# A change to a kernel

A Trainium2 kernel in raw Bass for eight cores. Each change is traced through the code before it is run; then its result is given, and at the end why.

## The inputs

From the reference program:

~~~python
D_MODEL = 1024
BATCH = 1
SEQ = 1024
DEPTH = 1
CHUNK = 64
N_MIXERS = 2
N_FOX = (DEPTH + N_MIXERS - 1) // N_MIXERS
N_S5 = DEPTH // N_MIXERS
FOX_HEADS = 16
FOX_HEAD_DIM = 64
FOX_WIDTH = FOX_HEADS * FOX_HEAD_DIM
Q_BLOCK = 128
FORGET_BIAS_INIT = 2.0
S5_WIDTH = D_MODEL
S5_GROUP = 16
S5_GROUPS = S5_WIDTH // S5_GROUP
S5_STATE = 64
DT_MIN = 1e-3
DT_MAX = 1e-1
PLE_DIM = 256
RMS_EPS = 1e-6
NEG_INF = -1e30
kernel_name = "fox_s5_interleaved_sandwich_ple"
~~~

The reference program's inputs, by name, type and shape, before any split over the cores:

~~~text
x: float32 [1, 1024, 1024]
p: float32 [1, 1, 1024, 256]
ln_pre: float32 [1, 1024]
ln_post: float32 [1, 1024]
fox_w_in: float32 [1, 1024, 4112]
fox_b_f: float32 [1, 16]
fox_w_out: float32 [1, 1024, 1024]
s5_w_in: float32 [0, 1024, 2048]
s5_lambda_re: float32 [0, 64, 64]
s5_lambda_im: float32 [0, 64, 64]
s5_log_dt: float32 [0, 64]
s5_b_re: float32 [0, 64, 64, 16]
s5_b_im: float32 [0, 64, 64, 16]
s5_c_re: float32 [0, 64, 16, 64]
s5_c_im: float32 [0, 64, 16, 64]
s5_d: float32 [0, 1024]
s5_w_glu: float32 [0, 1024, 1024]
s5_b_glu: float32 [0, 1024]
s5_w_out: float32 [0, 1024, 1024]
ple_w_proj: float32 [1, 256, 1024]
ple_w_gate: float32 [1, 1024, 1024]
ple_b_gate: float32 [1, 1024]
~~~

## The kernel

This version passes the check below. Parts that the changes do not touch are left out, as marked.

~~~python
from contextlib import ExitStack
import numpy as np
import concourse.bass as bass
from concourse import mybir
from concourse.alu_op_type import AluOpType as ALU
F32 = mybir.dt.float32
F32R = mybir.dt.float32r
ACT = mybir.ActivationFunctionType
CORES = 8
P = 128
D = 1024
T = 1024
KT = D // P
TT = T // P
HEADS = 16
HD = 64
PAIRS = HEADS // 2
OWN = P // CORES
PLE = 256
PK = PLE // P
EPS = 1e-6
NEG = -1e30
BIG = 3e38
HALF = 512
SCALE = HD ** -0.5
MMS = 3
S_HALF = (0, 0, 1)
M_HALF = (0, 1, 0)
CHUNK_HEADS = (5, 5, 6)
HEAD_AT = (0, 5, 10)
CHUNKS = len(CHUNK_HEADS)
CHUNK_W = [n * HD + (HEADS if c == 0 else 0) for c, n in enumerate(CHUNK_HEADS)]
FIRST_COLS, LATER_COLS = slice(0, CHUNK_W[0]), slice(CHUNK_W[0], 2 * CHUNK_W[0])
FIRST_PARTS = (slice(0, 2 * P), slice(2 * P, 4 * P), slice(4 * P, T))
WARM_UP = (8, 4)
FIRST_AT = tuple(part.start // P for part in FIRST_PARTS)
HEAD_X = KT + FIRST_PARTS[0].stop
HEAD_W = HEAD_X + CHUNK_W[0]
X_PARTS = [FIRST_PARTS] + [(slice(0, HALF), slice(HALF, T))] * 3 + [(slice(0, T),)] * (KT - 4)
STAGES = 4
BLOCK = 32
ROW_AT = 2 * (TT + 1)
KK = KT // 2
EARLY_END = KK + 1
UNITS = ([("V", c, i) for c in range(CHUNKS) for i in range(KK)]
# ... lines 46 to 50 left out
UNIT = {u: n for n, u in enumerate(UNITS)}
FIRST_K = UNIT["K", 1, 0]
def unit_width(u):
    kind, c, _ = UNITS[u]
    return 2 * CHUNK_W[c] if kind == "V" else D
FIRST_Q = UNIT["Q", 0, 0]
SPLIT_AT = (["A", "B", "kt1", "pt", "vs"] * len(UNITS))[:FIRST_K]
SPLIT_AT += ["A", "B", "xqt", "A", "w01", "B", "vc0", "A", "B", "vc1", "A", "vc2", "B", "kt0", "x0", "x1", "x3", "er"]
SPLIT_AT += [f"x{n}" for n in range(4, KT)] + ["A", "kt1", "w01"]
RAW_AT = [u % 3 if u < FIRST_Q else (0, 1, 2, "lp", "cb")[(u - FIRST_Q) % 5] if u < FIRST_K else 2 if u == FIRST_K
          else "in " + SPLIT_AT[u] for u in range(len(UNITS))]
def prior(places, u):
    before = [w for w in range(u) if places[w] == places[u]]
    return before[-1] if before else None
LO_DVE = [(kind == "V" and n < 2) or (u < FIRST_K and kind in "QZK" and u % 3 != 0)
          or (kind, n, i) in (("G", 0, 3), *(("G", 1, k) for k in range(KK))) for u, (kind, n, i) in enumerate(UNITS)]
def valid(kt):
    return P - OWN * kt
EARLY_KEYS = HALF // P
EARLY_AT = [sum(valid(j) for j in range(k)) for k in range(EARLY_KEYS + 1)]
EARLY_W = EARLY_AT[-1]
LATE_Q = valid(EARLY_KEYS)
STEPS = 3
LATE = 2
TURN_SEQ = (0, LATE, 1)
SB, A_BANK, B_BANK = 0, 7, 3
TB = [4] * (HEADS - 1) + [2]
LATE_TB = 5
OB = [6] * (HEADS - 1) + [0]
OT = 6
Q_BANK, Z_BANK = (2, 4), (5, 6)
Y_BANK, E_BANK, G_BANK, X1_BANK = (7, 1), (2, 3), (0, 4, 7), (5, 6, 1, 4)
P_TILE = 2
FINISH = (slice(0, HALF), slice(HALF, HALF + HALF // 2), slice(HALF + HALF // 2, D))
FILL = ([("K", p, h, k) for p in range(PAIRS) for h in range(2) for k in range(KT)]
        + [("Y", 0, h, k) for h in range(2) for k in range(KT - 2)])
LEAD = 4
def order():
    out, at = [], 0
    def fill(n):
        nonlocal at
        for f in FILL[at:at + n]:
            out.append(("fill", *f))
            if f[0] == "K" and f[3] == KT - 1:
                out.append(("k_drain", f[1], f[2]))
        at += n
    def split(*units):
        out.extend(("split", UNIT[u]) for u in units)
    def load(*units):
        out.extend(("load", UNIT[u]) for u in units)
    split(*(("Q", 1, i) for i in range(KK)))
    out += [("group", "Q", 0, k) for k in range(KT)] + [("q_drain", 0)]
    split(*(("Z", 0, i) for i in range(KK)))
    out += [("group", "Q", 1, k) for k in range(KT)] + [("q_drain", 1)]
    split(("K", 0, 0), *(("Z", 1, i) for i in range(KK)))
# ... lines 106 to 155 left out
    split(("Y", 0, 3))
    out += [("logits", pr), ("v_split", h1)]
    split(("Y", 1, 3))
    out += [("p_hi",), ("p_lo",)]
    split(("G", 0, 0))
    out += [("reduce", pr, j) for j in range(STEPS)] + [("top", pr)] + [("exp", pr, j) for j in TURN_SEQ]
    out += [("o_sum", h0 - 1), ("gate", h0 - 1)]
    fill(4)
    out += [("gate_turn", pr - 1), ("gate_split", pr - 1)]
    for j in TURN_SEQ:
        out += [("turn", pr, j), ("turn_split", pr, j)]
    fill(2)
    out += [("weigh", h0), ("fold", h0), ("sums", pr), ("weigh", h1), ("fold", h1)]
    split(("E", 0, 0), ("G", 0, 1))
    fill(1)
    out += [("o_sum", h0), ("gate", h0), ("o_sum", h1), ("gate", h1), ("bias_split",)]
    out += [("root_table",)]
    fill(1)
    out += [("fill", "Y", 0, 0, KT - 2), ("gate_turn", pr), ("gate_split", pr)]
    split(("G", 0, 2))
    out += [("fill", "Y", 0, 1, KT - 2)] + [("fill", "Y", 0, n, KT - 1) for n in range(2)]
    out += [("post_norm",), ("hi", UNIT["G", 0, 3])] + [("fill", "E", 0, n, k) for k in range(PK) for n in range(2)]
    out += [("x1_sum", 0), ("x1_turn", 0), ("x1_sum", 1), ("x1_turn", 1), ("y_late",), ("gate_bias",)]
    out += [("x1_split", 0), ("x1_sum", 2), ("x1_split", 1), ("x1_sum", 3), ("hi", UNIT["G", 1, 0]), ("lo", UNIT["G", 0, 3])]
    out += [("group", "G", 0, k) for k in range(2)] + [("x1_turn", 2), ("x1_turn", 3), ("x1_split", 2), ("x1_split", 3)]
    out += [("lo", UNIT["G", 1, 0])] + [("group", "G", 0, k) for k in range(2, KT)]
    split(*(("G", 1, i) for i in range(1, KK)))
    out += [("g_bias",)]
    out += [("sigmoid_table",), ("finish", 0)]
    for part in (1, 2):
        out += [("group", "G", part, k) for k in range(KT)] + [("finish", part)]
    return out
ORDER = order()
def build(nc, first, x_t, x_n, xq, xq_t, p_t, mask, w_units, f_bias, g_post, b_gate, scratch, rstd_row, out):
    with ExitStack() as ctx:
        def sb(name, shape, dt):
            return ctx.enter_context(nc.sbuf_tensor(name, shape, dt))
        def sem(name):
            return ctx.enter_context(nc.semaphore(name))
        vs = sb("vs", [P, 2, TT, 2, HD], F32R)
        qt = sb("qt", [P, 2, PAIRS, P], F32R)
        mask_sb = sb("mask_sb", [P, T], F32)
        pt = sb("pt", [P, 2 * D + 2 * P], F32R)
        sz = sb("sz", [P, D], F32)
        kw = sb("kw", [P, HALF], F32)
        ident = sb("ident", [P, P], F32)
        fold_ident = sb("fold_ident", [P, HD], F32)
        ones = sb("ones", [P, P], F32)
# ... lines 204 to 209 left out
        ycol = sb("ycol", [P, 7], F32)
# ... lines 211 to 216 left out
        def shared(name, shape):
            with nc.sbuf_tensor(name, shape, F32) as first:
                pass
            return first, sb(name + "_split", shape, F32R)
# ... lines 221 to 223 left out
        xqt_raw, xqt = shared("xqt", [P, 2, KT, P])
# ... lines 225 to 229 left out
        ps = ctx.enter_context(nc.psum_tensor("ps", [P, 8, HALF], F32))
        def f32(ap):
            return ap.bitcast(F32)
        def half(n):
            return slice(n * HALF, (n + 1) * HALF)
        def halves(ap):
            return ap[:, 0], ap[:, 1]
        def v_cols(pr):
            return v_w[:, :, pr * P:(pr + 1) * P]
# ... lines 239 to 250 left out
        def w_split(u, h):
            ap = split_place[SPLIT_AT[u]][h]
            return ap if len(ap.shape) == 3 else ap[:, 0:unit_width(u)]
        def w_cols(u, h, at, n):
            ap = split_place[SPLIT_AT[u]][h]
            return ap[:, at // P:(at + n) // P] if len(ap.shape) == 3 else ap[:, at:at + n]
        def w_raw(u):
            return raw_place[RAW_AT[u]][:, 0:unit_width(u)] if RAW_AT[u] in raw_place else place_raw[SPLIT_AT[u]]
# ... lines 259 to 269 left out
        x1, yg, work = v[:, 2], v[:, 3], v[:, 4]
# ... lines 271 to 292 left out
        (k_ready, x_free, k_whole, k_hi, k_lo, cb_masked, logits_ready, logits_set, probs_set, turned, pt_hi, pt_lo) = map(sem, (
            "k_ready", "x_free", "k_whole", "k_hi", "k_lo", "cb_masked", "logits_ready", "logits_set", "probs_set", "turned",
            "pt_hi", "pt_lo"))
        (q_blocked, top_set, sum_set) = map(sem, ("q_blocked", "top_set", "sum_set"))
        (vs_hi, vs_lo, pv_done, folded, rinv_set, o_summed, oz_set, oz_turned, oz_hi, oz_lo) = map(sem, (
            "vs_hi", "vs_lo", "pv_done", "folded", "rinv_set", "o_summed", "oz_set", "oz_turned", "oz_hi", "oz_lo"))
# ... lines 299 to 303 left out
        def lo_done(u):
            return (w_lo_dve if LO_DVE[u] else w_lo_pool), sum(LO_DVE[w] == LO_DVE[u] for w in range(u + 1))
        def loaded(u):
            return w_in[RAW_AT[u]], 16 * sum(RAW_AT[w] == RAW_AT[u] for w in range(u + 1))
        def turn_count(pr, j):
            return STEPS * pr + TURN_SEQ.index(j) + 1
        def x_pieces(k, i):
            return sum(len(parts) for parts in X_PARTS[1:k]) + i + 1
        def used(u):
            kind, n, i = UNITS[u]
            if kind == "K":
                return k_ready, 2 * n + 2
            if kind == "E" and n == PK - 1:
                return ple_ready, 2
            if kind != "E" and i == KK - 1:
                return (v_ready, (n + 1) * TT) if kind == "V" else ({"Q": q_ready, "Z": z_ready, "Y": y_ready, "G": g_ready}[kind], n + 1)
            inner = [w for w in range(u + 1) if UNITS[w][0] == "E" and UNITS[w][1] < PK - 1
                     or UNITS[w][0] not in "KE" and UNITS[w][2] < KK - 1]
            return w_used, len(inner)
        @block.sync
        def _(sp):
# ... lines 325 to 350 left out
            def x_tile_free(k):
                sp.wait_ge(*((x_free, k + 1) if k < KT - 1 else (k_ready, 2 * PAIRS)))
            def load_unit(u):
                before = prior(RAW_AT, u)
                if RAW_AT[u] not in raw_place:
                    place_free(u)
                elif before is not None:
                    sp.wait_ge(*lo_done(before))
                elif RAW_AT[u] in ("lp", "cb"):
                    sp.wait_ge(gate_dve, 6)
                raw, unit = w_raw(u), w_units[u, 0:P * unit_width(u)].rearrange("(p n) -> p n", p=P)
                if len(raw.shape) == 3:
                    unit = unit.rearrange("p (t n) -> p t n", t=TT)
                sp.dma_start(raw, unit).then_inc(w_in[RAW_AT[u]], 16)
            def load_bias(pr):
                for r in range(2):
                    if pr:
                        sp.wait_ge(logits_set, STEPS * (pr - 1) + r + 1)
                    sp.dma_start(cb_part[r], scratch[2 * pr + r:2 * pr + r + 1, half(0)].to_broadcast([P, HALF])).then_inc(cb_in[r], 16)
                if pr:
                    sp.wait_ge(logits_set, STEPS * pr)
                else:
                    sp.wait_ge(*lo_done(max(u for u in range(FIRST_K) if RAW_AT[u] == "cb")))
                for r in range(2):
                    sp.dma_start(cb_part[LATE][side[r]], scratch[2 * pr + r:2 * pr + r + 1, half(1)].to_broadcast([LATE_Q, HALF])
                                 ).then_inc(cb_in[LATE], 16)
            def load_rows(t):
                if t >= STAGES:
                    sp.wait_ge(squares, t - STAGES + 1)
                sp.dma_start(x_rows[t % STAGES], x_n[t]).then_inc(row_in[t % STAGES], 16)
            def load_piece(k, part, landed):
                sp.dma_start(v[:, k, part], x_t[k, P * part.start:P * part.stop].rearrange("(p n) -> p n", p=P)).then_inc(landed, 16)
# ... lines 383 to 422 left out
            for what, *a in ORDER:
# ... lines 424 to 435 left out
                if what == "late_load" and a[0] == "norm":
                    sp.wait_ge(logits_set, STEPS * PAIRS - 1)
                    sp.dma_start(g_post_b, g_post.to_broadcast([P, D])).then_inc(g_post_in, 16)
                    sp.wait_ge(logits_set, STEPS * PAIRS)
                    sp.dma_start(b_first, b_gate[:, half(0)].to_broadcast([P, HALF])).then_inc(b_in, 16)
            for n, part in enumerate(FINISH):
# ... lines 442 to 445 left out
        def _(pool):
            tt = nc.gpsimd.tensor_tensor
            def split_lo(u):
                if not LO_DVE[u]:
                    pool.wait_ge(w_hi, u + 1)
                    tt(w_split(u, 1), w_raw(u), f32(w_split(u, 0)), ALU.subtract).then_inc(w_lo_pool, 1)
            nc.gpsimd.memset(ident[:], 0.0).then_inc(zeros_set, 1)
            nc.gpsimd.memset(fold_ident[:], 0.0).then_inc(zeros_set, 1)
            nc.gpsimd.memset(f32(pt[:, 2 * D:]), 0.0).then_inc(zeros_set, 1)
            nc.gpsimd.memset(ones[:], 1.0).then_inc(const_set, 1)
            pool.wait_ge(zeros_set, 2)
            nc.gpsimd.affine_select(out=ident[:], in_=ident[:], compare_op=ALU.not_equal, fill=1.0, base=0,
                                    pattern=[[-1, P]], channel_multiplier=1).then_inc(const_set, 1)
            for r in range(2):
                pool.wait_ge(const_set, r + 2)
                nc.gpsimd.affine_select(out=fold_ident[:], in_=fold_ident[:], compare_op=ALU.not_equal, fill=1.0,
                                        base=-HD * r, pattern=[[-1, HD]], channel_multiplier=1).then_inc(const_set, 1)
            for u in range(FIRST_Q + KK):
                split_lo(u)
            for what, *a in ORDER:
                if what in ("split", "lo"):
                    split_lo(a[0])
                elif what == "mask":
                    pr, j = a
                    if pr == 0 and j == 0:
                        pool.wait_ge(mask_in, 16)
                    pool.wait_ge(cb_in[j], (32 if j == LATE else 16) * (pr + 1))
                    tt(cb_part[j], cb_part[j], mask_sb[:, half(j // LATE)], ALU.add).then_inc(cb_masked, 1)
                elif what == "p_lo":
                    pool.wait_ge(p_hi, 1)
                    tt(p_sp[1], p_raw, f32(p_sp[0]), ALU.subtract).then_inc(p_lo, 1)
                elif what == "v_split":
                    h = a[0]
                    pool.wait_ge(vs_hi, h + 1)
                    tt(vs[:, h % 2, :, 1, :], v[:, :, h * HD:(h + 1) * HD], f32(vs[:, h % 2, :, 0, :]),
                       ALU.subtract).then_inc(vs_lo, 1)
        @block.tensor
        def _(pe):
# ... lines 484 to 536 left out
            def group(kind, n, h, k):
# ... lines 538 to 542 left out
                pe.wait_ge(*lo_done(u))
                if kind == "Q" and first:
                    if h == 0:
                        pe.wait_ge(xqt_lo, 1)
                        pe.wait_ge(v_used_act, (CHUNKS - 1) * TT // 2 + Q_BANK[0] // 2 + 1)
                    else:
                        pe.wait_ge(v_used_dve, CHUNKS * TT // 2)
                        pe.wait_ge(v_used_act, CHUNKS * TT // 2)
                if kind == "K" and first and n:
                    pe.wait_ge(k_lo, 2 * n - 1 + h)
                if kind == "Y" and first:
                    if h == 0:
                        pe.wait_ge(k_lo, 2 * PAIRS - 1)
                    else:
                        pe.wait_ge(logits_set, STEPS * PAIRS - 1)
                if kind == "Y":
                    pe.wait_ge(oz_lo, k + 1)
                if kind == "E" and first:
                    pe.wait_ge(p_lo, 1)
                    pe.wait_ge(pt_lo, STEPS * PAIRS)
                if kind == "G":
                    pe.wait_ge(x1_lo, k // 2 + 1)
                for e in range(MMS):
                    s, m = S_HALF[e], M_HALF[e]
                    if kind == "K":
                        lhs, rhs = w_split(u, s)[:, k * P:(k + 1) * P], (xh, xl)[m][:, k, half(h)]
                    elif kind == "E":
                        lhs, rhs = p_sp[s][:, k], w_split(u, m)[:, half(h)]
                    else:
                        part = FINISH[h] if kind == "G" else slice(0, HALF)
                        n_cols = part.stop - part.start
                        lhs, rhs = (qt if kind == "Y" else xqt)[:, s, k], w_cols(u, m, k % 2 * HALF + part.start % HALF, n_cols)
                    to = ps[:, bank, 0:n_cols if kind in "QZYG" else HALF]
                    if len(rhs.shape) == 3:
                        to = to.rearrange("p (t n) -> p t n", n=P)
                    i = mm(to, lhs, rhs, start=(first and e == 0 and (kind != "G" or h < 2)), stop=(last and e == MMS - 1))
                ready = {"K": k_ready, "Y": y_ready, "E": ple_ready, "Q": q_ready, "Z": z_ready, "G": g_ready}[kind]
                if last:
                    i.then_inc(ready, 1)
                elif kind == "K" and n == PAIRS - 1 and h == 1:
                    i.then_inc(x_free, 1)
                elif h == 1 if kind == "E" else kind != "K" and k % 2 == 1 and h < 2:
                    i.then_inc(w_used, 1)
            for what, *a in ORDER:
# ... lines 587 to 596 left out
                elif what == "logits":
# ... lines 598 to 602 left out
                    if pr:
                        pe.wait_ge(logits_set, STEPS * pr)
                    for e in range(MMS):
                        for r in range(2):
# ... lines 607 to 617 left out
                elif what == "turn":
# ... lines 619 to 622 left out
                    elif j == LATE:
                        pe.wait_ge(pt_lo, STEPS * pr)
                    elif pr == PAIRS - 1 and j == 1:
                        pe.wait_ge(logits_set, STEPS * PAIRS)
                    else:
                        pe.wait_ge(pt_lo, STEPS * pr + j)
                    for key in range(EARLY_KEYS):
                        keys = slice(key * P, (key + 1) * P)
# ... lines 631 to 636 left out
                elif what == "weigh":
                    h = a[0]
                    pr, r = divmod(h, 2)
                    pe.wait_ge(pt_lo, STEPS * pr + 2 + r)
                    pe.wait_ge(vs_lo, h + 1)
                    if h == HEADS - 1:
                        pe.wait_ge(logits_set, STEPS * PAIRS)
                    elif h % 2:
                        pe.wait_ge(oz_set, h)
                    elif h:
                        pe.wait_ge(oz_lo, h // 2)
                    for key in range(TT):
                        if key < EARLY_KEYS:
# ... lines 650 to 652 left out
                            probs = pt_late[:, :, at:at + valid(key)]
                        m = mm(ps[:, OB[h], 0:2 * P].rearrange("p (h q) -> p h q", h=2)[:, :, 0:valid(key)],
                               vs[:, h % 2, key].rearrange("p h d -> p (h d)"), probs, start=(key == 0), stop=(key == TT - 1))
                    m.then_inc(pv_done, 1)
                elif what == "o_sum":
                    h = a[0]
                    pe.wait_ge(folded, h + 1)
                    at = 2 * P + h % 2 * HD
                    mm(ps[:, OB[h], at:at + HD], o_fold[:, h % 2], fold_ident[:], start=True, stop=True).then_inc(o_summed, 1)
                elif what == "gate_turn":
                    pr = a[0]
                    pe.wait_ge(oz_set, 2 * pr + 2)
                    turn(ps[:, OT, 3 * P:4 * P], oz[:], ident[:]).then_inc(oz_turned, 1)
                elif what == "gate_bias":
                    pe.wait_ge(bias_lo, 1)
                    pe.wait_ge(y_scaled, 1)
                    for row in (b_hi, b_lo):
                        mm(ps[:, G_BANK[2], 0:2 * P], one_row, row, start=(row is b_hi), stop=False)
                elif what == "x1_turn":
                    n = a[0]
                    pe.wait_ge(x1_set, n + 1)
                    pe.wait_ge(*((oz_lo, PAIRS), (oz_lo, PAIRS), (y_scaled, 2), (pt_lo, STEPS * PAIRS))[n])
                    for i in range(2):
                        m = turn(ps[:, X1_BANK[n], i * P:(i + 1) * P], x1[:, (2 * n + i) * P:(2 * n + i + 1) * P], ident[:])
                    m.then_inc(x1_turned, 1)
        @block.scalar
        def _(act):
            A = nc.scalar.activation
            def split_hi(u):
                act.wait_ge(*loaded(u))
                if u <= FIRST_K and prior(SPLIT_AT, u) is not None:
                    act.wait_ge(*used(prior(SPLIT_AT, u)))
                A(w_split(u, 0), w_raw(u), ACT.Copy).then_inc(w_hi, 1)
            def load_table(func):
                A(idle[:], ones[:, 0:1], func)
            act.wait_ge(const_set, 1)
            load_table(ACT.Sqrt)
            act.wait_ge(first_in, 16)
            A(xh[:, 0, FIRST_PARTS[0]], x0_first, ACT.Copy, scale=g_pre_sb[:, 0:1]).then_inc(x0_hi, 1)
            for part, landed in zip(FIRST_PARTS[1:], x0_in):
                act.wait_ge(landed, 16)
                A(xh[:, 0, part], v[:, 0, part], ACT.Copy, scale=g_pre_sb[:, 0:1]).then_inc(x0_hi, 1)
            act.wait_ge(*loaded(0))
            A(w_split(0, 0)[:, LATER_COLS], w_raw(0)[:, LATER_COLS], ACT.Copy).then_inc(w_hi, 1)
            for k in range(1, KT):
                for part, landed in zip(X_PARTS[k], x_in[k]):
                    act.wait_ge(landed, 16)
                    A(xh[:, k, part], v[:, k, part], ACT.Copy, scale=g_pre_sb[:, k:k + 1]).then_inc(x_hi, 1)
                if k % 2 == 0:
                    split_hi(k // 2)
            def square_rows(t):
                act.wait_ge(row_in[t % STAGES], 16 * (t // STAGES + 1))
                A(x_rows[t % STAGES], x_rows[t % STAGES], ACT.Square, accum_out=col[:, 0, t:t + 1]).then_inc(squares, 1)
# ... lines 706 to 709 left out
            for c in range(CHUNKS):
# ... lines 711 to 716 left out
                for t in range(0, TT, 2):
                    act.wait_ge(v_ready, c * TT + t + 1)
                    scale = col[:, 2, t:t + 1] if c else 1.0
                    if c == 0:
                        A(fl[:, t, :], ps[:, t, w:w + HEADS], ACT.Copy)
                    A(v[:, t, at:at + w], ps[:, t, 0:w], ACT.Copy, scale=scale).then_inc(v_used_act, 1)
                if c == 0:
                    for u in range(EARLY_END, 2 * KK):
# ... lines 725 to 729 left out
                    act.wait_ge(xq_scaled, 1)
                    A(xqt[:, 0].rearrange("p k n -> p (k n)"), xq_raw[:], ACT.Copy).then_inc(xqt_hi, 1)
                    act.wait_ge(col_dve, 1)
                    A(col[:, 3], col[:, 1], ACT.Sqrt).then_inc(col_act, 1)
                    load_table(ACT.Exp)
                if c == 1:
# ... lines 736 to 738 left out
                    act.wait_ge(gate_act, 1)
                    A(gate_work[3], gate_work[2], ACT.Ln, bias=1.0).then_inc(gate_act, 1)
            for what, *a in ORDER:
                if what in ("split", "hi"):
                    split_hi(a[0])
                elif what == "q_drain":
# ... lines 745 to 747 left out
                    act.wait_ge(q_ready, n + 1)
                    A(q_nat[:, half(n)], ps[:, Q_BANK[n]], ACT.Copy, scale=col[:, 2, TT:TT + 1]).then_inc(q_copied, 1)
                elif what == "q_split":
                    for n in range(2):
                        act.wait_ge(q_turned, n + 1)
                        A(qt[:, 0, 4 * n:4 * n + 4].rearrange("p i q -> p (i q)"), ps[:, n], ACT.Copy).then_inc(qt_hi, 1)
                elif what == "z_gate":
                    n = a[0]
                    act.wait_ge(z_ready, n + 1)
                    A(sz[:, half(n)], ps[:, Z_BANK[n]], ACT.Sigmoid, scale=col[:, 2, TT:TT + 1]).then_inc(z_sig, 1)
                elif what == "p_hi":
                    act.wait_ge(p_in, 16)
                    A(p_sp[0], p_raw, ACT.Copy).then_inc(p_hi, 1)
                elif what == "k_drain":
                    pr, n = a
                    act.wait_ge(k_whole, 2 * pr + n + 1)
                    A(kt_[:, pr % 2, 0, half(n)], ps[:, (A_BANK, B_BANK)[n]], ACT.Copy).then_inc(k_hi, 1)
                elif what == "v_split":
                    h = a[0]
                    if h >= 2:
                        act.wait_ge(pv_done, h - 1)
                    if h == 0:
                        act.wait_ge(v_used_dve, CHUNKS * TT // 2)
                        act.wait_ge(v_used_act, CHUNKS * TT // 2)
                        act.wait_ge(v_scaled, 2)
                    A(vs[:, h % 2, :, 0, :], v[:, :, h * HD:(h + 1) * HD], ACT.Copy).then_inc(vs_hi, 1)
                elif what == "q_block":
                    pr = a[0]
# ... lines 776 to 778 left out
                    else:
                        act.wait_ge(logits_ready, STEPS * pr)
                    for r in range(2):
                        A(q_blk[side[r], :, side[r]], f32(qt[side[r], :, pr, 0:LATE_Q]), ACT.Copy).then_inc(q_blocked, 1)
                elif what == "exp":
                    pr, j = a
                    act.wait_ge(top_set, 5 * pr + (5 if j == LATE else 3))
                    h = 2 * pr + j
                    top, total = ((late_max[:, pr:pr + 1], late_sum[:, pr, 0:1]) if j == LATE
                                  else (nmax[:, h:h + 1], rsum[:, h:h + 1]))
                    A(lp_part[j], lp_part[j], ACT.Exp, scale=-1.0, bias=top, accum_out=total).then_inc(probs_set, 1)
                elif what in ("root_table", "sigmoid_table"):
                    load_table(ACT.Sqrt if what == "root_table" else ACT.Sigmoid)
                elif what == "turn_split":
                    pr, j = a
                    act.wait_ge(turned, turn_count(pr, j))
                    if j == LATE:
                        if pr:
                            act.wait_ge(pv_done, 2 * pr)
                        A(pt_late[:, 0], ps[:, LATE_TB], ACT.Copy).then_inc(pt_hi, 1)
                    else:
                        if pr:
                            act.wait_ge(pv_done, 2 * pr + j - 1)
                        A(pt_early[j][:, 0], ps[:, TB[2 * pr + j], 0:EARLY_W], ACT.Copy).then_inc(pt_hi, 1)
                elif what == "gate_split":
                    pr = a[0]
                    act.wait_ge(oz_turned, pr + 1)
                    A(qt[:, 0, pr], ps[:, OT, 3 * P:4 * P], ACT.Copy).then_inc(oz_hi, 1)
                elif what == "post_norm":
                    for n in range(2):
                        act.wait_ge(y_ready, n + 1)
                        A(work[:, half(n)], ps[:, Y_BANK[n]], ACT.Square, scale=D ** -0.5, accum_out=ycol[:, n:n + 1]).then_inc(y_squared, 1)
                    act.wait_ge(ycol_dve, 1)
                    A(ycol[:, 3:4], ycol[:, 2:3], ACT.Sqrt).then_inc(ycol_act, 1)
                elif what == "x1_split":
                    n = a[0]
                    act.wait_ge(x1_turned, n + 1)
                    A(xqt[:, 0, 2 * n:2 * n + 2].rearrange("p k q -> p (k q)"), ps[:, X1_BANK[n], 0:2 * P], ACT.Copy).then_inc(x1_hi, 1)
                elif what == "finish":
                    n = a[0]
                    part = FINISH[n]
                    if n < 2:
                        act.wait_ge(g_biased, n + 1)
                        A(work[:, part], work[:, part], ACT.Sigmoid).then_inc(g_sig, 1)
                    else:
                        act.wait_ge(g_ready, n + 1)
                        A(work[:, part], ps[:, G_BANK[n], 0:part.stop - part.start], ACT.Sigmoid).then_inc(g_sig, 1)
        @block.vector
        def _(dve):
            tt, ts, stt = nc.vector.tensor_tensor, nc.vector.tensor_scalar, nc.vector.scalar_tensor_tensor
            def split_lo(u):
                if LO_DVE[u]:
                    dve.wait_ge(w_hi, u + 1)
                    tt(w_split(u, 1), w_raw(u), f32(w_split(u, 0)), ALU.subtract).then_inc(w_lo_dve, 1)
            def refine(mean, work_, factor, result, done, count, act_done):
                dve.wait_ge(act_done, 1)
                nc.vector.reciprocal(factor, work_).then_inc(done, 1)
                dve.wait_ge(done, count + 1)
                tt(work_, factor, factor, ALU.mult).then_inc(done, 1)
                dve.wait_ge(done, count + 2)
                tt(work_, work_, mean, ALU.mult).then_inc(done, 1)
                dve.wait_ge(done, count + 3)
                ts(work_, work_, -0.5, 1.5, ALU.mult, ALU.add).then_inc(done, 1)
                dve.wait_ge(done, count + 4)
                tt(result, factor, work_, ALU.mult).then_inc(done, 1)
                dve.wait_ge(done, count + 5)
            def x_rest(k, tokens, done, raw):
                stt(out=xl[:, k, tokens], in0=raw, scalar=g_pre_sb[:, k:k + 1], in1=f32(xh[:, k, tokens]),
                    op0=ALU.mult, op1=ALU.subtract).then_inc(done, 1)
            dve.wait_ge(first_in, 16)
            nc.vector.tensor_copy(w_split(0, 0)[:, FIRST_COLS], w0_first).then_inc(w0_hi, 1)
            dve.wait_ge(w0_hi, 1)
            tt(w_split(0, 1)[:, FIRST_COLS], w0_first, f32(w_split(0, 0)[:, FIRST_COLS]), ALU.subtract).then_inc(w0_lo, 1)
            for i, part in enumerate(FIRST_PARTS):
                dve.wait_ge(x0_hi, i + 1)
# ... lines 854 to 865 left out
            for c in range(CHUNKS):
# ... lines 867 to 869 left out
                if c == 1:
# ... lines 871 to 873 left out
                    v0 = v[:, :, 0:CHUNK_HEADS[0] * HD]
                    tt(fl[:], fl[:], rstd[:, :, None].to_broadcast([P, TT, HEADS]), ALU.mult).then_inc(v_scaled, 1)
                    tt(v0, v0, rstd[:, :, None].to_broadcast([P, TT, CHUNK_HEADS[0] * HD]), ALU.mult).then_inc(v_scaled, 1)
                for t in range(1, TT, 2):
                    dve.wait_ge(v_ready, c * TT + t + 1)
                    scale = col[:, 2, t:t + 1] if c else 1.0
                    if c == 0:
                        ts(fl[:, t, :], ps[:, t, w:w + HEADS], 1.0, None, ALU.mult)
                    ts(v[:, t, at:at + w], ps[:, t, 0:w], scale, None, ALU.mult).then_inc(v_used_dve, 1)
                if c == 0:
                    for u in range(EARLY_END, 2 * KK):
                        split_lo(u)
                    dve.wait_ge(xq_t_in, 16)
                    xq3 = xq_raw[:].rearrange("p (k n) -> p k n", k=KT)
                    tt(xq3, xq3, g_pre_sb[:, :, None].to_broadcast([P, KT, P]), ALU.mult).then_inc(xq_scaled, 1)
                    dve.wait_ge(xqt_hi, 1)
                    tt(xqt[:, 1].rearrange("p k n -> p (k n)"), xq_raw[:], f32(xqt[:, 0].rearrange("p k n -> p (k n)")),
                       ALU.subtract).then_inc(xqt_lo, 1)
                    dve.wait_ge(squares, TT)
                    dve.wait_ge(xq_squared, 1)
                    ts(col[:, 1], col[:, 0], 1.0 / D, EPS, ALU.mult, ALU.add).then_inc(col_dve, 1)
                    refine(col[:, 1], col[:, 3], col[:, 2], col[:, 2], col_dve, 1, col_act)
                    nc.vector.transpose(kw[:, 0:BLOCK], col[:].rearrange("p a b -> p (a b)")[:, 0:BLOCK]).then_inc(row_turned, 1)
                if c == 1:
                    w0, w1, w2, w3 = gate_work
                    dve.wait_ge(bf_in, 16)
                    dve.wait_ge(fl_turned, 1)
                    ts(w1, ps[0:HEADS, 0:2, :].rearrange("p b n -> p (b n)"), bf[:], None, ALU.add).then_inc(gate_dve, 1)
                    dve.wait_ge(gate_dve, 1)
                    stt(out=w2, in0=w1, scalar=-1.0, in1=w1, op0=ALU.mult, op1=ALU.min).then_inc(gate_dve, 1)
                    dve.wait_ge(gate_act, 2)
                    stt(out=w2, in0=w1, scalar=0.0, in1=w3, op0=ALU.min, op1=ALU.subtract).then_inc(gate_dve, 1)
                    nc.vector.memset(w0, 1.0).then_inc(gate_dve, 1)
                    dve.wait_ge(gate_dve, 4)
                    nc.vector.tensor_tensor_scan(w1, w0, w2, 0.0, ALU.mult, ALU.add).then_inc(gate_dve, 1)
                    dve.wait_ge(gate_dve, 5)
                    ts(w0, w1, -1.0 / SCALE, None, ALU.mult).then_inc(gate_dve, 1)
            for what, *a in ORDER:
                if what in ("split", "lo"):
                    split_lo(a[0])
                elif what == "q_split":
                    for n in range(2):
                        dve.wait_ge(qt_hi, n + 1)
                        rows = slice(4 * n, 4 * n + 4)
                        tt(qt[:, 1, rows].rearrange("p i q -> p (i q)"), ps[:, n],
                           f32(qt[:, 0, rows].rearrange("p i q -> p (i q)")), ALU.subtract).then_inc(qt_lo, 1)
                elif what == "z_gate":
                    n = a[0]
# ... lines 922 to 924 left out
                elif what == "k_drain":
# ... lines 926 to 930 left out
                    whole = ps[:, (A_BANK, B_BANK)[n]]
                    tt(whole, whole, rstd_b[:, half(n)], ALU.mult).then_inc(k_whole, 1)
                    dve.wait_ge(k_hi, i + 1)
                    tt(kt_[:, pr % 2, 1, half(n)], whole, f32(kt_[:, pr % 2, 0, half(n)]), ALU.subtract).then_inc(k_lo, 1)
                elif what == "reduce":
                    pr, j = a
                    dve.wait_ge(logits_ready, STEPS * pr + j + 1)
                    dve.wait_ge(cb_masked, STEPS * pr + j + 1)
                    if pr:
                        dve.wait_ge(turned, turn_count(pr - 1, j))
                    top = late_top[:, pr, 0:1] if j == LATE else nmax[:, 2 * pr + j:2 * pr + j + 1]
                    nc.vector.tensor_tensor_reduce(
                        out=lp_part[j], in0=ps[:, SB + j], in1=cb_part[j], scale=-SCALE, scalar=BIG,
                        op0=ALU.add, op1=ALU.min, accum_out=top).then_inc(logits_set, 1)
                elif what == "top":
                    pr = a[0]
                    dve.wait_ge(logits_set, STEPS * (pr + 1))
                    nc.vector.tensor_copy(late_top[side[0], pr, 1:2], late_top[side[1], pr, 0:1]).then_inc(top_set, 1)
                    dve.wait_ge(top_set, 5 * pr + 1)
                    for r in range(2):
                        head_top = nmax[side[0], 2 * pr + r:2 * pr + r + 1]
                        ts(head_top, head_top, late_top[side[0], pr, r:r + 1], None, ALU.min).then_inc(top_set, 1)
                    dve.wait_ge(top_set, 5 * pr + 3)
                    for r in range(2):
                        nc.vector.tensor_copy(late_max[side[r], pr:pr + 1], nmax[side[0], 2 * pr + r:2 * pr + r + 1]).then_inc(top_set, 1)
                elif what == "sums":
                    pr = a[0]
                    pair = slice(2 * pr, 2 * pr + 2)
                    dve.wait_ge(probs_set, STEPS * (pr + 1))
                    nc.vector.tensor_copy(late_sum[side[0], pr, 1:2], late_sum[side[1], pr, 0:1]).then_inc(sum_set, 1)
                    dve.wait_ge(sum_set, 3 * pr + 1)
                    for r in range(2):
                        head_sum = rsum[side[0], 2 * pr + r:2 * pr + r + 1]
                        ts(head_sum, head_sum, late_sum[side[0], pr, r:r + 1], None, ALU.add).then_inc(sum_set, 1)
                    dve.wait_ge(sum_set, 3 * pr + 3)
                    nc.vector.reciprocal(rinv[:, pair], rsum[:, pair]).then_inc(rinv_set, 1)
                elif what == "turn_split":
                    pr, j = a
                    dve.wait_ge(pt_hi, turn_count(pr, j))
                    if j == LATE:
                        tt(pt_late[:, 1], ps[:, LATE_TB], f32(pt_late[:, 0]), ALU.subtract).then_inc(pt_lo, 1)
                    else:
                        tt(pt_early[j][:, 1], ps[:, TB[2 * pr + j], 0:EARLY_W], f32(pt_early[j][:, 0]), ALU.subtract).then_inc(pt_lo, 1)
                elif what == "fold":
                    h = a[0]
# ... lines 976 to 978 left out
                    nc.vector.tensor_reduce(o_fold[:, h % 2], ps[:, OB[h], 0:2 * P].rearrange("p (h q) -> p q h", h=2),
                                            mybir.AxisListType.X, ALU.add).then_inc(folded, 1)
                elif what == "gate":
                    h = a[0]
                    dve.wait_ge(o_summed, h + 1)
                    dve.wait_ge(rinv_set, h // 2 + 1)
                    dve.wait_ge(z_gated, 2)
                    if h >= 2:
                        dve.wait_ge(oz_turned, h // 2)
                    at = 2 * P + h % 2 * HD
                    stt(out=oz[:, h % 2 * HD:(h % 2 + 1) * HD], in0=ps[:, OB[h], at:at + HD], scalar=rinv[:, h:h + 1],
                        in1=sz[:, h * HD:(h + 1) * HD], op0=ALU.mult, op1=ALU.mult).then_inc(oz_set, 1)
                elif what == "gate_split":
                    pr = a[0]
                    dve.wait_ge(oz_hi, pr + 1)
                    tt(qt[:, 1, pr], ps[:, OT, 3 * P:4 * P], f32(qt[:, 0, pr]), ALU.subtract).then_inc(oz_lo, 1)
                elif what == "post_norm":
                    dve.wait_ge(g_post_in, 16)
                    dve.wait_ge(y_squared, 1)
                    stt(out=yg[:, half(0)], in0=ps[:, Y_BANK[0]], scalar=-0.5, in1=g_post_b[:, half(0)],
                        op0=ALU.mult, op1=ALU.mult).then_inc(y_scaled, 1)
                    mean, root, inv, work_, factor = (ycol[:, i:i + 1] for i in range(2, 7))
                    dve.wait_ge(y_squared, 2)
                    ts(mean, ycol[:, 0:1], ycol[:, 1:2], EPS, ALU.add, ALU.add).then_inc(ycol_dve, 1)
                    dve.wait_ge(ycol_act, 1)
                    nc.vector.reciprocal(inv, root).then_inc(ycol_dve, 1)
                    dve.wait_ge(ycol_dve, 2)
                    stt(out=work_, in0=inv, scalar=mean, in1=inv, op0=ALU.mult, op1=ALU.mult).then_inc(ycol_dve, 1)
                    dve.wait_ge(ycol_dve, 3)
                    stt(out=factor, in0=work_, scalar=-3.0, in1=inv, op0=ALU.add, op1=ALU.mult).then_inc(ycol_dve, 1)
                    dve.wait_ge(ycol_dve, 4)
                elif what == "y_late":
                    stt(out=yg[:, half(1)], in0=ps[:, Y_BANK[1]], scalar=-0.5, in1=g_post_b[:, half(1)],
                        op0=ALU.mult, op1=ALU.mult).then_inc(y_scaled, 1)
                elif what == "bias_split":
                    dve.wait_ge(b_late_in, 16)
                    dve.wait_ge(logits_ready, STEPS * PAIRS)
                    nc.vector.tensor_copy(one_row, ones[0:1, :])
                    nc.vector.tensor_copy(b_hi, b_late[0:1, 2 * P:4 * P]).then_inc(bias_hi, 1)
                    dve.wait_ge(bias_hi, 1)
                    tt(b_lo, b_late[0:1, 2 * P:4 * P], f32(b_hi), ALU.subtract).then_inc(bias_lo, 1)
                elif what == "g_bias":
                    dve.wait_ge(g_ready, 1)
                    dve.wait_ge(b_in, 16)
                    tt(work[:, half(0)], ps[:, G_BANK[0]], b_first, ALU.add).then_inc(g_biased, 1)
                elif what == "x1_sum":
                    n = a[0]
                    if n == 0:
                        dve.wait_ge(xq_last_in, 16)
                    dve.wait_ge(y_scaled, n // 2 + 1)
                    part = slice(n * 2 * P, (n + 1) * 2 * P)
                    stt(out=x1[:, part], in0=yg[:, part], scalar=ycol[:, 6:7], in1=xq_last[:, part],
                        op0=ALU.mult, op1=ALU.add).then_inc(x1_set, 1)
                elif what == "x1_split":
                    n = a[0]
                    dve.wait_ge(x1_hi, n + 1)
                    rows = slice(2 * n, 2 * n + 2)
                    tt(xqt[:, 1, rows].rearrange("p k q -> p (k q)"), ps[:, X1_BANK[n], 0:2 * P],
                       f32(xqt[:, 0, rows].rearrange("p k q -> p (k q)")), ALU.subtract).then_inc(x1_lo, 1)
                elif what == "finish":
                    n = a[0]
                    dve.wait_ge(ple_ready, 2)
                    part = FINISH[n]
                    if n == 1:
                        dve.wait_ge(g_ready, 2)
                        tt(work[:, part], ps[:, G_BANK[1], 0:part.stop - part.start], b_late[:, part.start - HALF:part.stop - HALF],
                           ALU.add).then_inc(g_biased, 1)
                    cols = slice(part.start % HALF, (part.stop - 1) % HALF + 1)
                    dve.wait_ge(g_sig, n + 1)
                    tt(yg[:, part], ps[:, E_BANK[min(n, 1)], cols], work[:, part], ALU.mult).then_inc(g_mul, 1)
                    dve.wait_ge(g_mul, n + 1)
                    tt(yg[:, part], yg[:, part], x1[:, part], ALU.add).then_inc(g_add, 1)
def own_tokens(core):
    p = np.arange(P)
    return (TT - 1 - p // OWN) * P + OWN * core + p % OWN
def late_rows_twice(mask):
    late = mask[:LATE_Q, HALF:]
    return np.ascontiguousarray(np.concatenate([mask[:, :HALF], np.concatenate([late, late])], axis=1))
def lay_out_units(w_in, w_out, w_gate, w_ple):
    wq, wk, wv, wz, wf = np.split(w_in, [D, 2 * D, 3 * D, 4 * D], axis=1)
# ... lines 1059 to 1078 left out
def lay_out_x(x):
    tiles = x.T.reshape(KT, P, T)
    return np.stack([np.concatenate([tile[:, part].ravel() for part in parts]) for tile, parts in zip(tiles, X_PARTS)])
def kernel(**inputs):
# ... lines 1083 to 1098 left out
    for core in range(CORES):
# ... lines 1100 to 1108 left out
    aps = {n: nc.dram_tensor(n, v.shape, F32, kind="ExternalInput").ap() for n, v in cores[0].items()}
    scratch = nc.dram_tensor("scratch", (HEADS, T), F32, kind="Internal").ap()
    rstd_row = nc.dram_tensor("rstd_row", (TT, P), F32, kind="Internal").ap()
    out = nc.dram_tensor("out", (P, D), F32, kind="ExternalOutput").ap()
# ... lines 1113 to 1115 left out
    for core in range(CORES):
# ... lines 1117 to 1119 left out
~~~

## The check

Each version is built for the chip and then run in the instruction-level simulator with its race detector on. The run must end, and the outputs must be finite and agree with the reference within bounds. A version can fail by a data race, a semaphore race, a deadlock, NaN or inf, wrong values, a read of memory that it has not written, or a refusal by the build. The simulator fills memory that was never written with NaN and refuses most reads of bytes that still belong to an earlier tile. The race detector takes semaphore waits and drains, with what follows from them, as order. Queue order serves between TensorE's matmuls and transposes, except in the row-tile case below; on another engine it does not order a compute instruction's write after an earlier compute instruction's read, whatever the distance. It also counts as data races, when nothing orders them, two engines on one PSUM bank and 32-partition quadrant, reads included; two matmuls from different row tiles of one tiling mode into one bank and quadrant; and two Pool instructions in which different Q7 cores both read or both write the same 16 partitions, the cores being counted from each operand's start partition. A wait on an engine's compute instruction covers its earlier compute instructions. Most reads of SBUF or PSUM bytes last written under another tensor's name are refused, padding included.

## Change 1, to the kernel above

~~~diff
--- before.py
+++ after.py
@@ -79,8 +79,9 @@
 OB = [6] * (HEADS - 1) + [0]
 OT = 6
 Q_BANK, Z_BANK = (2, 4), (5, 6)
-Y_BANK, E_BANK, G_BANK, X1_BANK = (7, 1), (2, 3), (0, 4, 7), (5, 6, 1, 4)
+Y_BANK, E_BANK, G_BANK, X1_BANK = (7, 1), (2, 3), (0, 4, 7), (5, 6, 4, 1, 5)
 P_TILE = 2
+X1_PARTS = (slice(0, P), slice(P, 2 * P), *(slice(n * 2 * P, (n + 1) * 2 * P) for n in range(1, 4)))
 FINISH = (slice(0, HALF), slice(HALF, HALF + HALF // 2), slice(HALF + HALF // 2, D))
 FILL = ([("K", p, h, k) for p in range(PAIRS) for h in range(2) for k in range(KT)]
         + [("Y", 0, h, k) for h in range(2) for k in range(KT - 2)])
@@ -174,12 +175,14 @@
     out += [("fill", "Y", 0, 0, KT - 2), ("gate_turn", pr), ("gate_split", pr)]
     split(("G", 0, 2))
     out += [("fill", "Y", 0, 1, KT - 2)] + [("fill", "Y", 0, n, KT - 1) for n in range(2)]
-    out += [("post_norm",), ("hi", UNIT["G", 0, 3])] + [("fill", "E", 0, n, k) for k in range(PK) for n in range(2)]
-    out += [("x1_sum", 0), ("x1_turn", 0), ("x1_sum", 1), ("x1_turn", 1), ("y_late",), ("gate_bias",)]
-    out += [("x1_split", 0), ("x1_sum", 2), ("x1_split", 1), ("x1_sum", 3), ("hi", UNIT["G", 1, 0]), ("lo", UNIT["G", 0, 3])]
-    out += [("group", "G", 0, k) for k in range(2)] + [("x1_turn", 2), ("x1_turn", 3), ("x1_split", 2), ("x1_split", 3)]
-    out += [("lo", UNIT["G", 1, 0])] + [("group", "G", 0, k) for k in range(2, KT)]
-    split(*(("G", 1, i) for i in range(1, KK)))
+    e_fill = [("fill", "E", 0, n, k) for k in range(PK) for n in range(2)]
+    out += [("post_norm",), ("hi", UNIT["G", 0, 3])] + e_fill[:-1]
+    out += [("x1_sum", 0), ("x1_turn", 0), ("x1_sum", 1), ("x1_turn", 1), e_fill[-1], ("x1_sum", 2), ("x1_turn", 2), ("gate_bias",)]
+    out += [("x1_split", 0), ("x1_split", 1), ("y_late",), ("x1_split", 2), ("x1_sum", 3), ("x1_sum", 4)]
+    out += [("hi", UNIT["G", 1, 0]), ("hi", UNIT["G", 1, 1]), ("lo", UNIT["G", 0, 3])] + [("group", "G", 0, k) for k in range(3)]
+    out += [("x1_turn", 3), ("x1_turn", 4), ("x1_split", 3), ("x1_split", 4), ("lo", UNIT["G", 1, 0]), ("lo", UNIT["G", 1, 1])]
+    out += [("group", "G", 0, k) for k in range(3, KT)]
+    split(("G", 1, 2), ("G", 1, 3))
     out += [("g_bias",)]
     out += [("sigmoid_table",), ("finish", 0)]
     for part in (1, 2):
@@ -561,7 +564,7 @@
                     pe.wait_ge(p_lo, 1)
                     pe.wait_ge(pt_lo, STEPS * PAIRS)
                 if kind == "G":
-                    pe.wait_ge(x1_lo, k // 2 + 1)
+                    pe.wait_ge(x1_lo, k // 2 + 2 if k else 1)
                 for e in range(MMS):
                     s, m = S_HALF[e], M_HALF[e]
                     if kind == "K":
@@ -671,9 +674,10 @@
                 elif what == "x1_turn":
                     n = a[0]
                     pe.wait_ge(x1_set, n + 1)
-                    pe.wait_ge(*((oz_lo, PAIRS), (oz_lo, PAIRS), (y_scaled, 2), (pt_lo, STEPS * PAIRS))[n])
-                    for i in range(2):
-                        m = turn(ps[:, X1_BANK[n], i * P:(i + 1) * P], x1[:, (2 * n + i) * P:(2 * n + i + 1) * P], ident[:])
+                    pe.wait_ge(*((oz_lo, PAIRS), (oz_lo, PAIRS), (pt_lo, STEPS * PAIRS), (y_scaled, 2), (x1_lo, 1))[n])
+                    for at in range(X1_PARTS[n].start, X1_PARTS[n].stop, P):
+                        to = at - X1_PARTS[n].start
+                        m = turn(ps[:, X1_BANK[n], to:to + P], x1[:, at:at + P], ident[:])
                     m.then_inc(x1_turned, 1)
         @block.scalar
         def _(act):
@@ -808,12 +812,14 @@
                     for n in range(2):
                         act.wait_ge(y_ready, n + 1)
                         A(work[:, half(n)], ps[:, Y_BANK[n]], ACT.Square, scale=D ** -0.5, accum_out=ycol[:, n:n + 1]).then_inc(y_squared, 1)
+                    act.wait_ge(y_squared, 2)
                     act.wait_ge(ycol_dve, 1)
-                    A(ycol[:, 3:4], ycol[:, 2:3], ACT.Sqrt).then_inc(ycol_act, 1)
+                    A(ycol[:, 3:4], ycol[:, 1:2], ACT.Sqrt, bias=ycol[:, 0:1]).then_inc(ycol_act, 1)
                 elif what == "x1_split":
                     n = a[0]
                     act.wait_ge(x1_turned, n + 1)
-                    A(xqt[:, 0, 2 * n:2 * n + 2].rearrange("p k q -> p (k q)"), ps[:, X1_BANK[n], 0:2 * P], ACT.Copy).then_inc(x1_hi, 1)
+                    part = X1_PARTS[n]
+                    A(xqt[:, 0].rearrange("p k q -> p (k q)")[:, part], ps[:, X1_BANK[n], 0:part.stop - part.start], ACT.Copy).then_inc(x1_hi, 1)
                 elif what == "finish":
                     n = a[0]
                     part = FINISH[n]
@@ -998,15 +1004,17 @@
                     stt(out=yg[:, half(0)], in0=ps[:, Y_BANK[0]], scalar=-0.5, in1=g_post_b[:, half(0)],
                         op0=ALU.mult, op1=ALU.mult).then_inc(y_scaled, 1)
                     mean, root, inv, work_, factor = (ycol[:, i:i + 1] for i in range(2, 7))
+                    ts(ycol[:, 0:1], ycol[:, 0:1], EPS, None, ALU.add).then_inc(ycol_dve, 1)
                     dve.wait_ge(y_squared, 2)
-                    ts(mean, ycol[:, 0:1], ycol[:, 1:2], EPS, ALU.add, ALU.add).then_inc(ycol_dve, 1)
+                    dve.wait_ge(ycol_dve, 1)
+                    ts(mean, ycol[:, 1:2], ycol[:, 0:1], None, ALU.add).then_inc(ycol_dve, 1)
                     dve.wait_ge(ycol_act, 1)
                     nc.vector.reciprocal(inv, root).then_inc(ycol_dve, 1)
-                    dve.wait_ge(ycol_dve, 2)
+                    dve.wait_ge(ycol_dve, 3)
                     stt(out=work_, in0=inv, scalar=mean, in1=inv, op0=ALU.mult, op1=ALU.mult).then_inc(ycol_dve, 1)
-                    dve.wait_ge(ycol_dve, 3)
+                    dve.wait_ge(ycol_dve, 4)
                     stt(out=factor, in0=work_, scalar=-3.0, in1=inv, op0=ALU.add, op1=ALU.mult).then_inc(ycol_dve, 1)
-                    dve.wait_ge(ycol_dve, 4)
+                    dve.wait_ge(ycol_dve, 5)
                 elif what == "y_late":
                     stt(out=yg[:, half(1)], in0=ps[:, Y_BANK[1]], scalar=-0.5, in1=g_post_b[:, half(1)],
                         op0=ALU.mult, op1=ALU.mult).then_inc(y_scaled, 1)
@@ -1025,16 +1033,16 @@
                     n = a[0]
                     if n == 0:
                         dve.wait_ge(xq_last_in, 16)
-                    dve.wait_ge(y_scaled, n // 2 + 1)
-                    part = slice(n * 2 * P, (n + 1) * 2 * P)
+                    dve.wait_ge(y_scaled, 1 if n < 3 else 2)
+                    part = X1_PARTS[n]
                     stt(out=x1[:, part], in0=yg[:, part], scalar=ycol[:, 6:7], in1=xq_last[:, part],
                         op0=ALU.mult, op1=ALU.add).then_inc(x1_set, 1)
                 elif what == "x1_split":
                     n = a[0]
                     dve.wait_ge(x1_hi, n + 1)
-                    rows = slice(2 * n, 2 * n + 2)
-                    tt(xqt[:, 1, rows].rearrange("p k q -> p (k q)"), ps[:, X1_BANK[n], 0:2 * P],
-                       f32(xqt[:, 0, rows].rearrange("p k q -> p (k q)")), ALU.subtract).then_inc(x1_lo, 1)
+                    part = X1_PARTS[n]
+                    hi, lo = (xqt[:, s].rearrange("p k q -> p (k q)")[:, part] for s in range(2))
+                    tt(lo, ps[:, X1_BANK[n], 0:part.stop - part.start], f32(hi), ALU.subtract).then_inc(x1_lo, 1)
                 elif what == "finish":
                     n = a[0]
                     dve.wait_ge(ple_ready, 2)
~~~

### Trace

1. The diff, in order.
 - Constants: `X1_BANK` becomes (5, 6, 4, 1, 5). `X1_PARTS` is new: 0:128, 128:256, 256:512, 512:768, 768:1024.
 - `order()`: the last E fill moves behind two turns. `x1_sum 2` and turn 2 move early, `y_late` moves later, and there are five turns. hi and lo of G,1,1 are pulled ahead, and three G part-0 groups precede turn 3.
 - PE G wait on `x1_lo`: `k // 2 + 2 if k else 1`.
 - PE `x1_turn`: new wait tuple and a loop over the part.
 - ACT `post_norm`: waits on `y_squared` 2, then Sqrt of `ycol[:, 1:2]` with bias `ycol[:, 0:1]`.
 - ACT and DVE `x1_split`: slices of `xqt` by part.
 - DVE `post_norm`: an in-place `ts` on `ycol[:, 0:1]`; `ycol_dve` counts move by one.
 - DVE `x1_sum`: waits `1 if n < 3 else 2`.

2. Part coverage. Group k reads `xqt[:, s, k]`, flat columns 128k to 128k+128. k=0 needs part 0 and waits 1. k=1 needs part 1 and waits 1//2+2 = 2. k=2 and 3 need part 2 and wait 3. k=4 and 5 need part 3 and wait 4. k=6 and 7 need part 4 and wait 5. DVE emits the splits as 0, 1, 2, 3, 4, so the counts name the right parts.

3. `x1_sum` sources. Parts 0, 1, 2 end at column 512, which is `yg[:, half(0)]`, scaled at `y_scaled` 1. Parts 3 and 4 read half 1, written by `y_late`, and wait 2. On DVE `y_late` stands before `x1_sum 3`, so the count is reachable. The factor `ycol[:, 6:7]` is covered by `dve.wait_ge(ycol_dve, 5)`.

4. Statistics. ACT Square n=0 writes column 0 (`y_squared` 1), n=1 writes column 1 (`y_squared` 2). DVE has passed `dve.wait_ge(y_squared, 1)` before the new `ts` rewrites column 0, so the write follows ACT's accumulator write. Could the second Square collide? It writes column 1 only. ACT then waits `y_squared` 2 for its own column 1 and `ycol_dve` 1 for DVE's column 0; both operands of the Sqrt are ordered. ScalarE takes a [P,1] SBUF bias, as the existing Exp does. Nothing rewrites columns 0 or 1 afterwards. The value is col1 + col0 + EPS, the same as `mean`.

5. `ycol_dve` counts: eps add 1, mean 2, inv 3, work_ 4, factor 5. The mean waits 1 for its pointer scalar, which matters because the Trainium skill's Vector engine page says an unwaited statistic used as the next scalar reads stale. `work_` waits 3, covering inv and mean. `factor` waits 4 and the consumers wait 5. Only DVE increments it in the printed lines, so no wait can be met by another's increment. `ycol_act` 1 still orders `root`. The eps add follows `y_scaled` 1 without needing it.

6. Banks of the turns.
 - Turn 0, bank 5: earlier `LATE_TB`. It waits `oz_lo` 8, a DVE instruction after the last `turn_split`, whose own wait on `pt_hi` covers ACT's read.
 - Turn 1, bank 6: last read by the final `gate_split`, closed by the same count.
 - Turn 2, bank 4: `TB` for heads up to 14. The tuple gives `pt_lo` 24, all splits done.
 - Turn 3, bank 1 = `Y_BANK[1]`: waits `y_scaled` 2. That is `y_late`, before which DVE waited `y_squared` 2, so ACT's Square is covered too.
 - Turn 4, bank 5 again: is part 0 still being read? It waits `x1_lo` 1, which is DVE's read of that bank; DVE first waited `x1_hi` 1, ACT's read. Closed.

7. Bank 4 is also `G_BANK[1]`. Part 1 starts after part 0's k=7, which waited `x1_lo` 5, beyond split 2. Its first matmul starts with `first`, clearing the bits left by the transposes. Bank 0 of part 0 stays open from k=0 to k=7; turns 3 and 4 between them write banks 1 and 5, whose `first_mm` clears reach only their own bank according to the Trainium skill's PSUM page. Bank 7, open from `gate_bias`, is touched by nothing in between.

8. `gate_bias` now precedes `y_late`. It needs bank 7 free and waits `y_scaled` 1: DVE's read of `Y_BANK[0]`, itself behind `y_squared` 1. That needs no second half. Banks 2 and 3 of E meet none of the turns, and the last E fill's increment is only wanted as `ple_ready` 2 in `finish`. The order of `w_used` increments on PE is unchanged: E k=0 h=1, then G k=1, 3, 5.

9. Deadlock, per engine.
 - DVE: sum 0, 1, 2, split 0, 1, y_late, split 2, sum 3, 4, lo G03, split 3, 4, lo G10, G11.
 - PE: turn 0, 1, E, turn 2, bias, G k=0..2, turn 3, 4, G k=3..7.
 - ACT: split 0, 1, 2, hi G10, hi G11, split 3, 4.
 Turn 2 needs `x1_set` 3, issued before DVE blocks on `x1_hi` 1. G k=2 needs `x1_lo` 3, which needs hi split 2, which needs turn 2, already ahead. Turn 3 needs `x1_set` 4, behind `x1_lo` 3 on DVE only. Split 4 needs turn 4, whose `x1_lo` 1 is long past. G k=6 needs lo of G03, which DVE issues before split 3; its hi came right after `post_norm`. No cycle.

10. G,1,1 pulled ahead. Hi order is G03, G10, G11, G12, G13, keeping `w_hi >= u + 1` exact. All G,1 units have `LO_DVE` true, and DVE takes them in the same order, so the counts of `lo_done` hold; Pool has nothing moved. By the tail of `SPLIT_AT`, G11 lies in "A". Is that place free before k=3..7 of part 0 have run? Its hi waits `loaded(u)`, and the load goes through `place_free`, which is left out. The preceding "A" entry is twelve units back, before the seven entries x4, x5, x6, x7, er, x3, x1, so the earlier tenant cannot be a G part-0 unit if units follow the split order shown. The load cannot then need those groups on the printed evidence; the UNITS tail and `place_free` remain unseen.

11. `xqt` writes. `xqt` also hosts an earlier unit in the `SPLIT_AT` list, at the third tail entry. The x1 splits wait `x1_turned` n + 1, an increment on a PE turn that covers PE's earlier matmuls and their reads of `xqt`. New slices have widths 128 or 256, matching `ps[:, X1_BANK[n], 0:width]`. `lo` and `hi` are [P, width]; `hi` is bitcast as before. Part 4 in a late write touches columns 768:1024 only, which PE reads after `x1_lo` 5. The f32r output dtype is unchanged.

12. Weighing. No fault was reached. The riskiest new accesses are the second use of bank 5, closed by `(x1_lo, 1)`, and the Sqrt bias on a DVE-rewritten column, closed by `act.wait_ge(ycol_dve, 1)`. The remaining doubt is the unseen loading of G11 into "A". The forecast is a pass.

Verdict before the run: it passes the check (chance of passing: 88 in 100).

### Result

The version passed the check. It also gave the right result on a Trainium2 chip.

## Why change 1 passed

A near version failed with a data race:

~~~text
RaceCondition: Single-core race (core 0)
READ(ycol) without proper synchronization with prior op WRITE(ycol) which is DVE instruction #292, but this READ is only synchronized with DVE instructions through #290.
Prior Instruction I-3560 : DVE TensorScalarPtr out=[dt.float32@ycol_set:[[7, 128], [1, 1]]] in=[dt.float32@ycol_set:[[7, 128], [1, 1]], 0.000001] op0=AluOpType.add reverse0=False op1=AluOpType.bypass reverse1=False apply_transpose=False is_tensor_scalar_addr=False is_scalar_tensor_tensor=False is_tensor_tensor_scan=False negate_second_output=False  update:S[ycol_dve]++1
[cut]
~~~

From that version to this one:

~~~diff
--- before.py
+++ after.py
@@ -1007,4 +1007,5 @@
                     ts(ycol[:, 0:1], ycol[:, 0:1], EPS, None, ALU.add).then_inc(ycol_dve, 1)
                     dve.wait_ge(y_squared, 2)
+                    dve.wait_ge(ycol_dve, 1)
                     ts(mean, ycol[:, 1:2], ycol[:, 0:1], None, ALU.add).then_inc(ycol_dve, 1)
                     dve.wait_ge(ycol_act, 1)
~~~

The easiest place to break was the new chain on `ycol[:, 0:1]`. DVE rewrites that column with `ts(ycol[:, 0:1], ycol[:, 0:1], EPS, None, ALU.add)`, and the next DVE instruction, `ts(mean, ycol[:, 1:2], ycol[:, 0:1], None, ALU.add)`, takes it as its scalar.

`dve.wait_ge(y_squared, 2)` between them covers ACT's accumulator writes, not DVE's eps add. The line that orders the pair is `dve.wait_ge(ycol_dve, 1)`.

The near version lacks exactly that line. Its message names the write, the add of 0.000001 that updates `ycol_dve`, as DVE #292, and says that the read is synchronized only through #290. The reader is cut from the message. It is likely the mean `ts`, since the one differing line guards it and ACT's Sqrt has its own `act.wait_ge(ycol_dve, 1)`.

The rule comes from the message and the statement of the check: on one engine other than TensorE, queue order alone does not make this read safe. The Trainium skill's Vector engine page agrees for the chip, where an unwaited `[P,1]` statistic used as the next scalar was measured stale. The near version on a chip: not run.

The later waits move up by one (3, 4, 5), so the added increment satisfies none of them early.

The trace in hindsight. The forecast was right. Step 5 decided it: it names the wait of 1 for the mean's pointer scalar and gives the stale-read reason. Step 4 closes ACT's side of the same column. The recount agrees: eps 1, mean 2, inv 3, `work_` 4, factor 5; `x1_lo` waits 1, 2, 3, 3, 4, 4, 5, 5 for k=0 to 7; the previous "A" in the tail of `SPLIT_AT` is twelve entries back.

Step 10 rested on the left-out UNITS tail and `place_free`; the result settles that doubt for the check, and the correct chip run agrees. Step 12 ranked the Sqrt bias and bank 5 as riskiest, while the near version failed on the `ycol_dve` edge of step 5.

To carry over. When a Vector instruction is split so that a second one takes the first one's `[P,1]` result as its scalar, check that a wait that covers the first one (here on its own increment) or an explicit drain stands between them, and that every wait on that semaphore meant for a later instruction moves up.
